# A change to a kernel

A Trainium2 kernel in Tile. Each change is traced through the code before it is run; then its result is given, and at the end why.

## The inputs

From the reference program:

~~~python
D_MODEL = 1024
BATCH = 1
SEQ = 1024
DEPTH = 2
GRID_W = 64
CTX_LEN = 256
Q_BLOCK = 128
ROPE_THETA = 10000.0
EPS = 1e-6
N_MOD = 6
MLA_HEADS = 8
MLA_NOPE = 64
MLA_ROPE = 32
MLA_V = 64
MLA_Q_RANK = 384
MLA_KV_RANK = 256
POOL_WINDOWS = (2, 4, 8, 16)
POOL_WIDTH = 512
POOL_GROUP = POOL_WIDTH // len(POOL_WINDOWS)
MIX0_IN = MLA_Q_RANK + MLA_KV_RANK + MLA_ROPE + POOL_WIDTH
MIX0_OUT = MLA_HEADS * MLA_V + POOL_WIDTH
GQA_HEADS = 8
GQA_KV_HEADS = 2
GQA_HEAD_DIM = 128
GQA_GROUP = GQA_HEADS // GQA_KV_HEADS
GQA_Q_W = GQA_HEADS * GQA_HEAD_DIM
GQA_KV_W = GQA_KV_HEADS * GQA_HEAD_DIM
D_FF = 2816
CONV_W = 3
N_EVEN = (DEPTH + 1) // 2
N_ODD = DEPTH // 2
kernel_name = 'hybrid_mla_pool_gqa_convffn_dit'
_drawn_inputs = setup_inputs
def setup_inputs(seed: int = 0) -> dict:
    key = jax.random.key(seed)
    ks = iter(jax.random.split(key, 32))
    D = D_MODEL
    def normal(shape, scale=1.0):
        return jax.random.normal(next(ks), shape, jnp.float32) * scale
    def gain(shape):
        return 1.0 + 0.05 * normal(shape)
    return {
        'x': normal((BATCH, SEQ, D)),
        'c': normal((BATCH, D)),
        'ctx': normal((BATCH, CTX_LEN, D)),
        'c_ctx': normal((D,)),
        'w_mod': normal((DEPTH, D, N_MOD * D), D ** -0.5),
        'b_mod': normal((DEPTH, N_MOD * D), 0.02),
        'mix0_w_in': normal((N_EVEN, D, MIX0_IN), D ** -0.5),
        'mla_g_q': gain((N_EVEN, MLA_Q_RANK)),
        'mla_w_uq': normal((N_EVEN, MLA_Q_RANK, MLA_HEADS * (MLA_NOPE + MLA_ROPE)), MLA_Q_RANK ** -0.5),
        'mla_g_kv': gain((N_EVEN, MLA_KV_RANK)),
        'mla_w_uk': normal((N_EVEN, MLA_KV_RANK, MLA_HEADS * MLA_NOPE), MLA_KV_RANK ** -0.5),
        'mla_w_uv': normal((N_EVEN, MLA_KV_RANK, MLA_HEADS * MLA_V), MLA_KV_RANK ** -0.5),
        'pool_w': normal((N_EVEN, len(POOL_WINDOWS), POOL_GROUP, POOL_GROUP), POOL_GROUP ** -0.5),
        'pool_scale': gain((N_EVEN, POOL_WIDTH)),
        'mix0_w_out': normal((N_EVEN, MIX0_OUT, D), MIX0_OUT ** -0.5),
        'gqa_w_in': normal((N_ODD, D, GQA_Q_W + 2 * GQA_KV_W), D ** -0.5),
        'gqa_g_q': gain((N_ODD, GQA_HEAD_DIM)),
        'gqa_g_k': gain((N_ODD, GQA_HEAD_DIM)),
        'gqa_w_out': normal((N_ODD, GQA_Q_W, D), GQA_Q_W ** -0.5),
        'ffn_w_up': normal((DEPTH, D, 2 * D_FF), D ** -0.5),
        'ffn_conv_w': normal((DEPTH, CONV_W, D_FF), CONV_W ** -0.5),
        'ffn_conv_b': normal((DEPTH, D_FF), 0.02),
        'ffn_w_down': normal((DEPTH, D_FF, D), D_FF ** -0.5),
        'g_final': gain((D,)),
    }
def setup_inputs(seed=0):
    import zlib
    import numpy as np
    out = dict(_drawn_inputs(seed))
    spreads = {}
    factors = {'ctx': 3.414,
     'mla_g_q': 8.0,
     'mla_g_kv': 5.288,
     'gqa_g_q': 8.0,
     'gqa_g_k': 8.0,
     'ffn_conv_b': 5.111}
    for name, (base, spread) in spreads.items():
        noise = np.random.default_rng([zlib.crc32(name.encode()), seed]).standard_normal(out[name].shape)
        drawn = base * np.exp(spread * noise) if base else spread * noise
        out[name] = __import__('jax').numpy.asarray(drawn.astype(out[name].dtype))
    for name, factor in factors.items():
        out[name] = (out[name] * factor).astype(out[name].dtype)
    return out
~~~

## The kernel

This version passes the check below. Parts that the changes do not touch are left out, as marked.

~~~python
import numpy as np
import concourse.bass as bass
import concourse.tile as tile
from concourse import mybir
F32 = mybir.dt.float32
F32R = mybir.dt.float32r
BF16 = mybir.dt.bfloat16
AF = mybir.ActivationFunctionType
ALU = mybir.AluOpType
AX = mybir.AxisListType
PSUM = bass.MemoryType.PSUM
D = 1024
NLAT = 1024
NCTX = 256
T = NLAT + NCTX
# ... lines 16 to 21 left out
LATE = 2
# ... lines 23 to 28 left out
def f32(ap):
    return ap.bitcast(F32)
def backbone(tc, a):
    nc = tc.nc
    V, S, P, PE, dma = nc.vector, nc.scalar, nc.gpsimd, nc.tensor, nc.sync
    live = []
    def pool(name, bufs, side, space=None):
# ... lines 36 to 40 left out
        live.append(cm)
# ... lines 42 to 52 left out
    cpool, _ = pool("const", 1, "left")
# ... lines 54 to 60 left out
    mods = [cpool.tile([128, 48, 2], F32, name=f"mod{l}") for l in (0, 1)]
    mod = {(l, w): mods[l][:, :, w] for l in (0, 1) for w in (0, 1)}
# ... lines 63 to 66 left out
    wpool, _ = pool("w", 1, "left")
    def wload(src, n=1024, p=None, tag="w", bufs=2, halves=True):
        p = p or wpool
        raw = wpool.tile([128, 1024], F32, name="raw", tag="raw", bufs=2)
        dma.dma_start(raw[:, :n], src)
        def split(act=False, later=False):
            hi, lo = [p.tile([128, 1024], F32R, name=f"w{z}", tag=tag + z if halves else tag, bufs=bufs) for z in "hl"]
            def low(eng=V):
                eng.tensor_sub(lo[:, :n], raw[:, :n], f32(hi[:, :n]))
                return hi, lo
            if act:
                S.copy(hi[:, :n], raw[:, :n])
            else:
                P.tensor_scalar(out=hi[:, :n], in0=raw[:, :n], scalar1=1.0, scalar2=0.0, op0=ALU.mult, op1=ALU.add)
            return low if later else low()
        return split
    def wsplit(src, n=1024, **kw):
        return wload(src, n, **kw)()
    def wk(w, k, m0=0, m1=128):
        return tuple(x[:, k * 128 + m0 : k * 128 + m1] for x in w)
    class Tmp:
# ... lines 88 to 91 left out
        def __call__(self, tag, n, dt=F32):
# ... lines 93 to 95 left out
            if tag in self.turn:
                p = self.turn[tag].pop(0)
                self.turn[tag].append(p)
# ... lines 99 to 103 left out
    def newton(v, ss, n, width, tmp, dst):
# ... lines 105 to 108 left out
        def rest():
            V.tensor_mul(ln, dst, dst)
            V.scalar_tensor_tensor(out=v, in0=ln, scalar=-0.5, in1=v, op0=ALU.mult, op1=ALU.mult)
            V.scalar_tensor_tensor(out=dst, in0=v, scalar=1.5, in1=dst, op0=ALU.add, op1=ALU.mult)
        return rest
    def add_squares(xs, n, tmp, eng=None, acc=None):
        for j, x in enumerate(xs):
# ... lines 116 to 123 left out
    def squares(xs, n, tmp, eng=None, acc=None):
# ... lines 125 to 129 left out
    def total(sq, n, psb):
        _, hi, lo = sq
        bank = psb("ss")[:, :n]
        PE.matmul(bank, ones, hi, start=True, stop=False)
        PE.matmul(bank, ones, lo, start=False, stop=True)
        return bank
    def rms_of(sq, n, width, tmp, psb, dst):
        newton(sq[0], total(sq, n, psb), n, width, tmp, dst)()
    def rms(xs, n, width, tmp, psb, dst):
        rms_of(squares(xs, n, tmp), n, width, tmp, psb, dst)
    def norm(xs, n, tmp, psb):
        r = tmp("r", n)
        rms(xs, n, D, tmp, psb, r)
        return r
    def modulate(xs, r, n, m, first, tmp, dsts):
        for k, (x, dst) in enumerate(zip(xs, dsts)):
            for f in modulate1(k, x, r, n, m, first, tmp, dst):
                f()
    def modulate1(k, x, r, n, m, first, tmp, dst, pool=True):
# ... lines 149 to 153 left out
        def scale():
            t.append(tmp("y" if k % 2 == 0 else "z", n))
# ... lines 156 to 171 left out
    rowp, _ = pool("row", 1, "left")
# ... lines 173 to 182 left out
    def load_silc(tile_of):
        sil = []
        for w in (0, 1):
            sil.append(tile_of(f"silc{w}"))
# ... lines 187 to 192 left out
    def mod_cols(l, n, k, whos, wm=None):
        i = n * 8 + k
        wm = wm or mod_load(l, n, k)
        for j, w in enumerate(whos):
# ... lines 197 to 216 left out
        if (mt, c) not in raws:
# ... lines 218 to 222 left out
    def low_of(mts, c):
# ... lines 224 to 226 left out
        else:
            t = [low_tile(F32R).rearrange("p (i n) -> p i n", i=2) for _ in mts]
# ... lines 229 to 233 left out
    def alloc_h(p, c, bufs):
        n = CH[c][1]
        if n == 512:
            return [tuple(p.tile([128, 512], F32R, name="h", tag="h", bufs=bufs) for _ in "hl") for _ in range(8)]
        res = []
        for _ in range(4):
            t = [p.tile([128, 2, 256], F32R, name="h", tag="h", bufs=bufs) for _ in "hl"]
# ... lines 241 to 243 left out
    def psb(name="b"):
        return ps.tile([128, 512], F32, name=name, tag="b", bufs=8)
    xp, close_xp = pool("xin", 1, "right")
    tmp = Tmp(xp, x=2, y=2, z=2, hi=2, lo=2, r=2, mrow=1)
    xin, H = {}, {}
    win = {}
    order = [4, 5, 6, 7, 8, 9, 3, 2, 1, 0]
    def getw(i, **kw):
        if i < len(order) and order[i] not in win:
            win[order[i]] = wload(a["win0"][order[i]], **kw)
    def split(mt):
        if mt in win and callable(win[mt]):
            win[mt] = win[mt](mt not in (4, 5, 6))
# ... lines 257 to 271 left out
    def mm_part(mt, c):
        b = psb()[:, : CH[c][1]]
        mm3(b, [(wk(win[mt], k), H[c][k]) for k in range(8)])
# ... lines 275 to 277 left out
    def load_x(c):
        c0, n = CH[c]
        xin[c] = []
        for k in range(8):
# ... lines 282 to 287 left out
            if c == 1 and k > 3:
                xin[c].append(hp.tile([128, 512], F32, name="xin", tag="h", bufs=40))
                dma.dma_start(xin[c][k], a["xl"][k, :, c0 : c0 + n])
                continue
# ... lines 292 to 294 left out
            xin[c].append(t)
    def load_mod(n, half):
        res = []
        for k in range(8):
            res.append(hp.tile([128, 512], F32, name="wn", tag="h", bufs=40))
            dma.dma_start(res[-1], a["wmodn"][n, half, k])
        return res
    def mod_rows(ws):
        b = psb("mod")[:2]
# ... lines 304 to 308 left out
    def mod_turn(n, half, t, one):
        b = psb("turn")
        for m in range(4):
            PE.transpose(b[:, 2 * m : 2 * m + 2], t[:, m * 128 : m * 128 + 128], ident[:2, :2])
        i = n * 8 + half * 4
# ... lines 314 to 346 left out
    getw(0)
    getw(1)
# ... lines 349 to 352 left out
    rms_of(sq, 512, D, tmp, psb, r)
# ... lines 354 to 358 left out
    split(4)
    split(5)
    getw(2, p=xp, tag="w", bufs=1)
# ... lines 362 to 365 left out
    def parts(mts, c, ks, banks):
        for k in ks:
            for mt in mts:
                if mt not in banks:
                    banks[mt] = psb()[:, : CH[c][1]]
                mm3(banks[mt], [(wk(win[mt], k), H[c][k])], first=k == 0, last=k == 7)
# ... lines 372 to 378 left out
    split(6)
# ... lines 380 to 382 left out
    ss2 = total(sq2, 256, psb)
# ... lines 384 to 392 left out
    ss1 = total(sq1, 512, psb)
# ... lines 394 to 406 left out
    tp, close_tp = pool("ta", 1, "right")
    tmp = Tmp(tp, x=3, y=2, hi=2, lo=2, r=1)
    edge = tp.tile([128, 4, 16], F32, name="edge")
    dma.dma_start(edge, a["edge"])
    rt = tp.tile([128, 2, NLAT], F32, name="rt")
    dma.dma_start(rt, a["rt"])
    d_qr = tc.dram_tile([4, 128, T], F32, name="d_qr")
    d_kr = tc.dram_tile([2, 32, T], F32, name="d_kr")
    d_po = tc.dram_tile([4, 2, 128, T], F32, name="d_po")
    jobs = [(0, n, k) for n in (2, 3) for k in range(8)]
    ph = tp.tile([128, 512], F32R, name="ph")
    pl = tp.tile([128, 512], F32R, name="pl")
    class LowRank:
# ... lines 420 to 423 left out
        def sum(self):
            self.ss = total(self.sq, self.n, psb)
        def root(self):
            self.r = tmp("r", self.n)
            self.rest = newton(self.sq[0], self.ss, self.n, self.width, tmp, self.r)
        def apply(self):
            self.rest()
            parts = low_of(self.mts, self.c)
            for i, (x, (hi, lo)) in enumerate(zip(self.xs, parts)):
# ... lines 433 to 436 left out
    def rope_eo(e, o, c, dst, rows, keep, eng=P):
        c0, n = CH[c]
        if c < 2:
            cs, sn = rt[:rows, 0, c0 : c0 + n], rt[:rows, 1, c0 : c0 + n]
            res = []
            for x, y, op in ((e, o, ALU.subtract), (o, e, ALU.add)):
# ... lines 443 to 446 left out
                res.append(r)
        else:
            res = [e, o]
        def rest():
            ps = [[t[:rows] for t in tmp.pair(n)] for _ in res]
            for r, (hi, _) in zip(res, ps):
                S.copy(hi, r)
            for i, (r, (hi, lo)) in enumerate(zip(res, ps)):
                V.tensor_sub(lo, r, f32(hi))
                dma.dma_start(dst(i, 0), f32(hi[:keep]))
                dma.dma_start(dst(i, 1), f32(lo[:keep]))
        return rest
    class PoolOut:
# ... lines 460 to 467 left out
        def product(self, c):
            self.b[c] = psb()[:, : CH[c][1]]
            mm3(self.b[c], [(wk((ph, pl), self.g), self.x[c])])
# ... lines 471 to 479 left out
    def qk(j, bank):
        res = []
        for x, (src, k0, nk) in enumerate(((Q, 0, 3), (KV, 3, 2))):
            for c in (2, 0, 1):
                def piece(x=x, src=src, k0=k0, nk=nk, c=c):
                    c0, n = CH[c]
                    b = bank()[:, :n]
                    mm3(b, [(wk(wqk[j], k0 + k), low[src[k], c]) for k in range(nk)])
                    for i in (0, 1):
# ... lines 489 to 493 left out
                        if x == 0 and c == 2:
                            for z, t in enumerate((hi, lo)):
                                dma.dma_start(f32(t[64:80, :]), d_qr[z, h * 16 : h * 16 + 16, :])
                                dma.dma_start(f32(t[80:96, :]), d_qr[2 + z, h * 16 : h * 16 + 16, :])
                res.append(piece)
        return res
    def window(mt):
        prow = prows[mt]
        wd = WINDOWS[mt]
        cur, step = prow, 1
        while step < wd:
            h0 = 1 if step == 1 else step // 2
            nxt = row(1, name="psum")
            if step == 1:
# ... lines 508 to 512 left out
            cur, step = nxt, step * 2
        def rest():
            for s0, n in ((PADL, NLAT), (PADC, NCTX)):
                V.tensor_mul(cur[:, s0 : s0 + 8], cur[:, s0 : s0 + 8], edge[:, mt, 0:8])
                V.tensor_mul(cur[:, s0 + n - 8 : s0 + n], cur[:, s0 + n - 8 : s0 + n], edge[:, mt, 8:16])
                V.scalar_tensor_tensor(
                    out=prow[:, s0 : s0 + n], in0=cur[:, s0 : s0 + n], scalar=1.0 / wd, in1=prow[:, s0 : s0 + n],
                    op0=ALU.mult, op1=ALU.subtract,
                )
        return rest
    def mod_stream(n):
        b = [psb("mod")[:2] for _ in (0, 1)]
        def step(k):
            w = wpool.tile([128, 1024], F32, name="wn", tag="raw", bufs=2)
            dma.dma_start(w, a["wmodg"][n, k])
            for h in (0, 1):
                PE.matmul(b[h], scol[:, k, :], w[:, h * 512 : h * 512 + 512], start=k == 0, stop=k == 7)
# ... lines 530 to 534 left out
        return [lambda k=k: step(k) for k in range(8)] + [end]
    jobs = [(0, 3, k) for k in range(8)]
    loaded = []
    def bg():
        if loaded:
            loaded.pop(0)()
        if jobs:
            j = jobs.pop(0)
            wm = mod_load(*j, tp)
            loaded.append(lambda: mod_cols(*j, (0, 1), wm))
    in_order = tc.manual_schedule(engines=ENGINES)
    in_order.__enter__()
    getw(3)
    split(7)
    getw(4)
# ... lines 550 to 554 left out
    k0.root()
    split(8)
    k1 = LowRank(KV, 256, GKV, 1)
    b = mm_part(7, 2)
    getw(5)
    k0.apply()
    evac(7, 2, b)
    k2.root()
# ... lines 563 to 566 left out
    k1.root()
    evac(7, 1, b)
    praw = wpool.tile([128, 1024], F32, name="raw", tag="raw", bufs=2)
    dma.dma_start(praw[:, :512], a["pw"])
    part(8, 0)
    split(9)
# ... lines 573 to 577 left out
    getw(6)
    q0.sum()
    q2.sum()
    q0.root()
# ... lines 582 to 587 left out
    q2.root()
    q1.sum()
    b2 = mm_part(9, 2)
    split(3)
    q2.apply()
    q1.root()
    getw(7)
# ... lines 595 to 600 left out
    def steps(n=1):
        for _ in range(n):
            stream.pop(0)()
    fs = {}
    def eo(c):
        c0, n = CH[c]
        xs = [low[mt, c] for mt in Q]
        e, o = psb()[:, :n], psb()[:, :n]
# ... lines 609 to 614 left out
    split(2)
# ... lines 616 to 625 left out
    weo = wload(a["weo"], 768)
# ... lines 627 to 634 left out
    getw(8)
# ... lines 636 to 640 left out
    split(1)
# ... lines 642 to 647 left out
    getw(9)
# ... lines 649 to 652 left out
    po[3].product(0)
    po[3].parts(1)
    po[3].product(2)
# ... lines 656 to 659 left out
    split(0)
    po[3].product(1)
# ... lines 662 to 669 left out
    wqk[0] = wload(a["wqk"][0], 640)
# ... lines 671 to 674 left out
    po[2].product(0)
    po[2].parts(1)
    po[2].product(2)
# ... lines 678 to 682 left out
    po[2].product(1)
    evac(0, 2, b)
    wv = wload(a["wuv"])
# ... lines 686 to 696 left out
    heads = [[[kqp.tile([128, T], F32R, name=f"{x}{i}{z}") for z in "hl"] for x in "qk"] for i in range(3)]
    for _, k in heads:
        for z in (0, 1):
            dma.dma_start(f32(k[z][64:96, :]), d_kr[z])
    fill = qk(0, psb)
    fill.pop(0)()
    fill.pop(0)()
    wv = wv(True)
    po[1].product(0)
    po[1].parts(1)
    po[1].product(2)
    po[1].out(0)
    fill.pop(0)()
    po[1].product(1)
# ... lines 711 to 713 left out
    fill.pop(0)()
# ... lines 715 to 717 left out
    fill.pop(0)()
    po[0].product(0)
    po[0].parts(1)
    po[0].product(2)
    po[0].out(0)
    fill.pop(0)()
    po[0].product(1)
# ... lines 725 to 731 left out
    d_al = tc.dram_tile([3, 128, T], F32, name="d_al")
    class Attn:
        def __init__(self, p, psp, half, prob):
            self.p, self.ps, self.half, self.prob = p, psp, half, prob
            self.now, self.exps, self.early, self.units, self.late, self.fill = 0, [], [], [], [], []
        def bank(self, tag="S"):
            return self.ps.tile([128, 512], F32, name=tag, tag=tag, bufs={"S": 4, "T": 3}[tag])
        def slot(self, scores=None):
# ... lines 740 to 744 left out
            if self.exps and self.exps[0][0] < self.now:
                _, n, f = self.exps.pop(0)
                f()
                if n < 512 and self.exps and self.exps[0][0] < self.now and self.exps[0][1] < 512:
                    self.exps.pop(0)[2]()
            for f in todo:
                f()
            first = self.units.pop(0)[1]() if self.units and self.units[0][0]() else None
            if len(self.late) >= LATE or (first is None and self.late):
                self.late.pop(0)()
            if first:
                self.late.append(first)
            if self.fill:
                self.fill.pop(0)()
        def flush(self):
            while self.exps or self.early or self.units or self.late:
                self.slot()
        def stage(self, qat, kh, kl, q0, lat, sc, *weigh):
# ... lines 763 to 768 left out
            for pieces in plan:
                def scores(pieces=pieces):
                    t = self.bank()
                    todo = []
                    for n, (i, kc) in enumerate(pieces):
# ... lines 774 to 779 left out
                        todo.append(lambda r=rows[i], o=o, kc=kc: r.piece(o, kc))
# ... lines 781 to 783 left out
        class Row:
            def __init__(self, at, i, n, scale, neg):
                self.at, self.i, self.n, self.scale, self.neg = at, i, n, scale, neg
                self.parts, self.ready = [], None
                self.mx = at.p.tile([128, 4], F32, name="mx", tag="mx", bufs=8)
                self.sm = at.p.tile([128, 4], F32, name="sm", tag="sm", bufs=8)
                self.p = None
            def piece(self, s, kc):
                mx, n, at = self.mx, self.n, self.at
                j = len(self.parts)
                self.parts.append((s, kc))
# ... lines 795 to 799 left out
                if isinstance(self.neg, float):
# ... lines 801 to 804 left out
                for j, (s, kc) in enumerate(parts):
                    at.exps.append((at.now, s.shape[-1], lambda s=s, kc=kc, j=j: self.exp(s, kc, j)))
            def exp(self, s, kc, j):
                if self.p is None:
                    self.p = self.at.prob()
                o = self.p[:, kc : kc + s.shape[-1]] if self.n > 1 else self.p
                S.activation(o, s, AF.Exp, scale=self.scale, bias=self.mx[:, 3:4], accum_out=self.sm[:, j : j + 1])
                if j == self.n - 1:
                    self.at.early.append(self.normalise)
            def normalise(self):
# ... lines 815 to 819 left out
                self.ready = self.at.now
        def weigh(self, rows, kts, pv, done):
            out = []
            n = len(kts)
            def ready():
                return all(r.ready and r.ready + LAG <= self.now for r in rows)
            for u in range(0, n, 2):
                def first(u=u):
                    tb = self.bank("T")
# ... lines 829 to 832 left out
                    hi, lo = self.half("th"), self.half("tl")
                    S.copy(hi, tb)
                    V.tensor_sub(lo, tb, f32(hi))
                    def second():
                        if u == 0:
                            out.append(self.ps.tile([128, 256], F32, name="pv", tag="pv", bufs=1))
                        for j in (0, 1):
# ... lines 840 to 842 left out
                            for x, (st, mv) in enumerate(ops):
# ... lines 844 to 847 left out
                self.units.append((ready, first))
    def vpart(t, bank):
        t0 = t % 4 * 128
        b = bank()
        mm3(b, [(tuple(x[:, t0 : t0 + 128] for x in low[KV[k], t // 4]), tuple(x[:, k * 512 : k * 512 + 512] for x in wv)) for k in range(2)])
# ... lines 853 to 858 left out
    for t in range(NV):
        vpart(t, psb)
# ... lines 861 to 863 left out
    ring = [row(0, name="p")] + [row(1, name="p") for _ in (0, 1)] + [ap.tile([128, T], F32, name=f"p{i}") for i in (0, 1)]
    def prob():
        ring.append(ring.pop(0))
        return ring[-1][:, :T]
    at = Attn(ap, psS, lambda name: ap.tile([128, 512], F32R, name=name, tag=name, bufs=LATE + 1), prob)
# ... lines 869 to 871 left out
    at.fill += [lambda t=t: vpart(t, lambda: at.bank("T")) for t in range(NV, 10)]
    for h in range(8):
# ... lines 874 to 879 left out
        elif j < 3:
            at.fill += qk(j + 1, lambda: at.bank("T"))
        def pv(t, h=h):
            return (vt[t][:, h, :],)
        def done(q0, last, i=i, j=j):
            def f(out):
# ... lines 886 to 891 left out
                if last and i == 1 and j < 3:
                    dma.dma_start(d_al[j], al[:, :T])
# ... lines 894 to 897 left out
        for q0 in (0, 256, 1024, 512, 768):
            if q0 == 1024:
                at.stage(qat, *ks, q0, False, lambda i: (SC0, -SC0), (8, 9), pv, done(q0, False))
            else:
                at.stage(qat, *ks, q0, True, lambda i: (SC0, -SC0), range(10), pv, done(q0, q0 == 768))
    at.flush()
# ... lines 904 to 908 left out
    xlp, _ = pool("x", 1, "left")
    xl = [xlp.tile([128, NLAT], F32, name=f"x{k}") for k in range(8)]
    keep, close_keep = pool("keep", 1, "right")
    silc = load_silc(lambda name: keep.tile([128, D], F32, name=name, tag="wx", bufs=2))
    xc = keep.tile([128, 2048], F32, name="xc", tag="xc").rearrange("p (k n) -> p k n", k=8)
# ... lines 914 to 922 left out
    def psb(name="b"):
        return ps.tile([128, 512], F32, name=name, tag="b", bufs=8)
    def project(ws, groups, ops, l, first, ks):
        jobs = [(g, mt) for g in range(len(groups)) for mt in range(8)]
        got = {0: first}
        def get(i):
            if i < len(jobs) and i not in got:
                got[i] = wsplit(ws[jobs[i][1]])
        for i, (g, mt) in enumerate(jobs):
            for q, c in enumerate(groups[g]):
                n = CH[c][1]
                b = psb()[:, :n]
# ... lines 935 to 959 left out
    tmp = Tmp(np_, x=3, y=2, z=1, hi=1, lo=1)
    H = {}
    KS = (0, 2, 1, 4, 3, 6, 5, 7)
    class Norm:
# ... lines 964 to 976 left out
        def split(self):
            self.sq = (self.acc,) + tmp.pair(self.n)
            S.copy(self.sq[1], self.acc)
            V.tensor_sub(self.sq[2], self.acc, f32(self.sq[1]))
        def total(self):
            self.ss = total(self.sq, self.n, psb)
        def root(self):
            self.r = tmp("r", self.n)
            self.rest = newton(self.acc, self.ss, self.n, D, tmp, self.r)
# ... lines 986 to 989 left out
        def mods(self, between=(), pool=True, ks=range(8)):
            between = list(between)
            a, b, c = zip(*[self.mod(k, pool) for k in ks])
            if not pool:
                for k in range(len(ks) + 1):
                    for f in (a[k : k + 1] + b[k : k + 1] + (c[k - 1 : k] if k else ())):
                        f()
                return
            plan = [a[0], a[1], b[0], 0, c[0], b[1], a[2], c[1], b[2], a[3], 0, c[2], a[4], 0, b[4], b[3], c[4], c[3], a[5], a[6], 0, b[6], 0, c[6], b[5], c[5], a[7], 0, 0, b[7], c[7]]
            for f in plan:
                if f:
                    f()
                elif between:
                    between.pop(0)()
            for f in between:
                f()
    def normed(l, c, first):
        H[c] = alloc_h(hp, c, HB)
        n = CH[c][1]
        modulate(xs_of(c), norm(xs_of(c), n, tmp, psb), n, mod[l, 1 if c == 2 else 0], first, tmp, H[c])
    for g, mt in project(a["wout0"], ((0, 2), (1,)), A, 0, w0out, (4, 5, 6, 7, 0, 1, 2, 3)):
# ... lines 1011 to 1015 left out
    def ffn(l, chunks, mods, finish):
# ... lines 1017 to 1030 left out
        mods = list(mods)
        for f in range(NF):
# ... lines 1033 to 1038 left out
            def gate(c):
                n = CH[c][1]
                b = psb("g")[:, :n]
                mm3(b, [(wk(W[f, 0], k), H[c][k]) for k in range(8)])
                S.copy(g[:, G0[c] : G0[c] + n], b)
            def upper(c):
                n = CH[c][1]
                us[c] = psb("u")[:, :n]
# ... lines 1047 to 1065 left out
            def product(c, d, c0=None, n=None, b=None):
                if n is None:
                    c0, n = CH[c]
                b = psb("d")[:, :n] if b is None else b
                mm3(b, [(wk(W[e, 2], d), tuple(x[:, c0 : c0 + n] for x in acts[e])) for e in (f - 1, f)])
                def update():
                    x = xc[:, d, :] if c == 2 else xl[d][:, c0 : c0 + n]
                    m = mod[l, 1 if c == 2 else 0]
                    V.scalar_tensor_tensor(out=x, in0=b, scalar=m[:, 40 + d : 41 + d], in1=x, op0=ALU.mult, op1=ALU.add)
                return update
            if f == NF - 1:
                finish(gate, upper, conv, mix, lambda: down(f), product, lambda _, n: fp.tile([128, 1284], F32, name="sq", tag="g", bufs=2)[:, :n])
# ... lines 1078 to 1086 left out
            for _ in range(4):
                if mods:
                    mod_cols(*mods.pop(0))
            if f % 2 == 1:
                for c in chunks:
                    for d in range(8):
                        product(c, d)()
# ... lines 1094 to 1096 left out
    wx = {}
    regions = []
    def finish0(gate, upper, conv, mix, down, product, spare):
        regions.append(tc.manual_schedule(engines=ENGINES))
        regions[-1].__enter__()
        down()
        wx["q0"] = wload(a["win1"][0], p=keep, tag="wx", halves=False)
        gate(0)
        gate(1)
        conv(0)
        upper(0)
        wx["q0"] = wx["q0"]()
        wx["v0"] = wload(a["wv1"][0])
        mix(0)
        upper(1)
        wx["v1"] = wload(a["wv1"][1])
        conv(1)
        mix(1)
        for c in (0, 2, 1):
            norms[c] = Norm(1, c, 0)
        n0, n2, n1 = norms[0], norms[2], norms[1]
        for d in range(8):
            product(0, d)()
            n0.add()
        gate(2)
        upper(2)
        n0.split()
        conv(2)
        wx["v0"] = wx["v0"](True, True)(P)
        ups = [product(1, d) for d in range(3)]
        n0.total()
        mix(2)
        tables("natural_log_exp_and_others", False)
        n0.root()
        ups += [product(1, d) for d in range(3, 8)]
        for f in ups[:4]:
            f()
        wx["v1"] = wx["v1"](True, True)(P)
        n0.rest()
        for d in range(0, 8, 2):
            b = psb("d")
            fs = [product(2, d + i, b=b[:, i * 256 : i * 256 + 256]) for i in (0, 1)]
            ups.append(lambda fs=fs: [f() for f in fs])
        n0.mods(ups[4:])
    mods1 = [(0, 5, k, (0, 1)) for k in range(8)] + [(1, n, k, (0, 1) if n < 2 else (0,)) for n in range(6) for k in range(8)]
    ffn(0, (0, 1, 2), mods1, finish0)
    vp, close_vp = pool("v1", 1, "left")
    v1 = [None] * 10
    def v1_of(t):
        if v1[t] is None:
            v = vp.tile([128, 512], F32R, name=f"v1{t}", tag={4: "hi", 5: "lo", 6: "y", 7: "z"}.get(t, f"v{t}"))
            v1[t] = v[:, :256], v[:, 256:]
        return v1[t]
    rq, nrq = (vp.tile([128, 8, 8], F32, name=n) for n in ("rq", "nrq"))
    tp, close_tp = pool("tb", 1, "right")
    tmp.also(vp, "hi", "lo", "y", "z")
    rc = tp.tile([128, NLAT], F32, name="rc")
    rs = tp.tile([128, NLAT], F32, name="rs")
    dma.dma_start(rc, a["rc"])
    dma.dma_start(rs, a["rs"])
    k1 = [[row(g, F32R, f"k1{g}{h}") for h in "hl"] for g in (0, 1)]
    qtiles = {}
    def q_of(h, c):
        c0, n = CH[c]
        if h in (2, 3):
            if h not in qtiles:
                qtiles[h] = keep.tile([128, NLAT], F32, name="q", tag="wx", bufs=2)
            return qtiles[h][:, c0 : c0 + n]
        if h < 2:
            if 0 not in qtiles:
                qtiles[0] = keep.tile([128, 2048], F32, name="q", tag="xc")
            return qtiles[0][:, c0 + h * 1024 :][:, :n]
        if (h, c) not in qtiles:
            qtiles[h, c] = hp.tile([128, 512], F32, name="q", tag="h", bufs=HB)
        return qtiles[h, c]
    def rope1(b, c, gcol, dst, n):
        c0 = CH[c][0]
        t = tmp("y", n)
        V.scalar_tensor_tensor(out=t, in0=b, scalar=cols[:, gcol : gcol + 1], in1=rc[:, c0 : c0 + n], op0=ALU.mult, op1=ALU.mult)
        for d0 in (0, 64):
            s0 = 64 - d0
            V.scalar_tensor_tensor(
                out=dst[d0 : d0 + 64], in0=b[s0 : s0 + 64], scalar=cols[s0 : s0 + 64, gcol : gcol + 1],
                in1=rs[s0 : s0 + 64, c0 : c0 + n], op0=ALU.mult, op1=ALU.mult,
# ... lines 1181 to 1190 stand in the diff
        mm3(b, [(wk(win[mt], k), H[c][k]) for k in ks], first=ks[0] == 0, last=ks[-1] == 7)
        return b
    class Key:
        def __init__(self, g, c, b):
            self.g, self.c, self.b, self.n = g, c, b, CH[c][1]
            self.sq = squares([b], self.n, tmp)
        def middle(self):
            n = self.n
            ss, self.r = total(self.sq, n, psb), tmp("r", n)
            self.rest = newton(self.sq[0], ss, n, 128, tmp, self.r)
            self.t = tmp("z", n)
            if self.c < 2:
                rope1(self.b, self.c, G1K, self.t, n)
        def end(self):
            c0, n = CH[self.c]
            t = self.t
            self.rest()
            if self.c < 2:
                V.tensor_mul(t, t, self.r)
            else:
                V.scalar_tensor_tensor(out=t, in0=self.b, scalar=cols[:, G1K : G1K + 1], in1=self.r, op0=ALU.mult, op1=ALU.mult)
            hi, lo = (x[:, c0 : c0 + n] for x in k1[self.g])
            S.copy(hi, t)
            V.tensor_sub(lo, t, f32(hi))
    ssq = {}
    class Query:
        def __init__(self, h, c, b):
            self.h, self.c, self.b = h, c, b
            sq, (hi, lo) = tmp("y", 512), tmp.pair(512)
            S.activation(sq, b, AF.Square)
            P.tensor_scalar(out=hi, in0=sq, scalar1=1.0, scalar2=0.0, op0=ALU.mult, op1=ALU.add)
            V.tensor_sub(lo, sq, f32(hi))
            self.sq = hi, lo
        def middle(self):
            h, i = self.h, (self.h // 4, self.c)
            if i not in ssq:
                ssq[i] = psb("ssq")
            st = sel[:, 112 - 16 * h : 240 - 16 * h]
            for z, x in enumerate(self.sq):
                PE.matmul(ssq[i], st, x, start=h % 4 == 0 and z == 0, stop=h % 4 == 3 and z == 1)
            rope1(self.b, self.c, G1Q, q_of(h, self.c), 512)
        def end(self):
            if (self.h, self.c) == (3, 1):
                for c in (0, 1):
                    r = roots(0, c)
                    later.append(lambda c=c, r=r: scales(0, c, r, psb))
    wv = wx["v0"], wx["v1"]
    def values(ts, ks, banks, bank=lambda: psb("v")):
        c = ts[0] // 4
        for k in ks:
            for t in ts:
                if t not in banks:
                    banks[t] = bank()[:, :256]
                t0 = t * 128 - CH[c][0]
                mm3(banks[t], [(tuple(x[:, t0 : t0 + 128] for x in H[c][k]), tuple(x[:, (k % 4) * 256 : (k % 4) * 256 + 256] for x in wv[k // 4]))], first=k == 0, last=k == 7)
    def keep_values(ts, banks):
        for t in ts:
            hi, lo = v1_of(t)
            S.copy(hi, banks[t])
            V.tensor_sub(lo, banks[t], f32(hi))
    def roots(g, c):
        r, v = f32(half("r")), f32(half("v"))
        newton(v, ssq.pop((g, c)), 512, 128, tmp, r)()
        return r
    def scales(g, c, r, bank):
        b = bank()
        for i in range(4):
            PE.transpose(b[:, i * 128 : i * 128 + 128], r[:, i * 128 : i * 128 + 128], ident)
        x, y = (t[:, 4 * c : 4 * c + 4, 4 * g : 4 * g + 4] for t in (rq, nrq))
        S.activation(x, b.rearrange("p (i h z) -> p i h z", i=4, z=16)[:, :, 4 * g : 4 * g + 4, 0], AF.Copy, scale=128 ** -0.5)
        P.tensor_scalar(out=y, in0=x, scalar1=-1.0, scalar2=1.0, op0=ALU.mult, op1=ALU.mult)
    def half(name):
        return hp.tile([128, 512], F32R, name=name, tag="h", bufs=HB)
    n0, n2, n1 = norms[0], norms[2], norms[1]
# ... lines 1265 to 1272 stand in the diff
    b = product(0, 0, range(6))
# ... lines 1274 to 1289 stand in the diff
        last, started = started, None
        if last:
            last.middle()
        if pending:
            mt, c, b = pending.pop(0)
# ... lines 1295 to 1363 stand in the diff
    close_ps()
    close_tp()
    close_n()
    ap, close_ap = pool("att1", 1, "right")
    psS, close_psS = pool("psS1", 1, None, PSUM)
    at = Attn(ap, psS, half, lambda: ap.tile([128, T], F32, name="p", tag="p", bufs=5))
    A = {c: [None] * 8 for c in (0, 1)}
    qs = {}
    def qsplit(h):
        qs[h] = [wpool.tile([128, NLAT], F32R, name=f"q{z}", tag=f"w{z}", bufs=2) for z in "hl"]
        def piece(c):
            hi, lo = (x[:, 512 * c : 512 * c + 512] for x in qs[h])
            P.tensor_scalar(out=hi, in0=q_of(h, c), scalar1=1.0, scalar2=0.0, op0=ALU.mult, op1=ALU.add)
            V.tensor_sub(lo, q_of(h, c), f32(hi))
        return [lambda: piece(0), lambda: piece(1)]
    def vfill(t):
        b = {}
        values((t,), range(8), b, lambda: at.bank("T"))
        keep_values((t,), b)
    at.fill += [lambda t=t: vfill(t) for t in (6, 7)]
    at.fill += [lambda c=c: scales(1, c, rB[c], lambda: at.bank("T")) for c in (0, 1)]
    for h in range(8):
        g = h // 4
        for q0 in (0, 256, 512, 768):
            if q0 == 512:
                if h < 7:
                    at.fill += qsplit(h + 1)
                else:
                    w1out = wsplit(a["wout1"][0])
            def done(out, h=h, c=q0 // 512, o=q0 % 512):
                if A[c][h] is None:
                    A[c][h] = (half("oh"), half("ol"))
                hi, lo = (x[:, o : o + 256] for x in A[c][h])
                t = f32(half("vo")[:, :256])
                S.copy(t, out)
                P.tensor_scalar(out=hi, in0=t, scalar1=1.0, scalar2=0.0, op0=ALU.mult, op1=ALU.add)
                P.tensor_sub(lo, t, f32(hi))
            def pv(t, g=g):
                return tuple(x[:, g * 128 : g * 128 + 128] for x in v1[t])
            def qat(q, h=h):
                if h == 0:
                    return tuple(x[:, q % 512 : q % 512 + 128] for x in q0s[q // 512])
                return tuple(x[:, q : q + 128] for x in qs[h])
            def sc(i, h=h, t=q0 // 128):
                return rq[:, t + i, h : h + 1], nrq[:, t + i, h : h + 1]
            at.stage(qat, *k1[g], q0, True, sc, range(10), pv, done)
    at.flush()
    regions[-1].__exit__(None, None, None)
    close_psS()
    close_ap()
    close_vp()
    close_keep()
    ps, close_ps = pool("pse", 1, None, PSUM)
    def psb(name="b"):
        return ps.tile([128, 512], F32, name=name, tag="b", bufs=8)
    np_, close_n = pool("n2", 1, "right")
    tmp = Tmp(np_, x=2, y=2, z=2, hi=1, lo=1, r=1)
    for g, mt in project(a["wout1"], ((0,), (1,)), A, 1, w1out, range(8)):
        if mt == 7:
            normed(1, g, 3)
    def finish1(gate, upper, conv, mix, down, product, spare):
        regions.append(tc.manual_schedule(engines=ENGINES))
        regions[-1].__enter__()
        down()
        gate(0)
        gate(1)
        conv(0)
        upper(0)
        upper(1)
        mix(0)
        conv(1)
        mix(1)
        tables("natural_log_exp_and_others", False)
        pieces = ((0, 512), (512, 256), (768, 256))
        late = None
        for c0, n in pieces:
            acc = tmp("x", n)
            for d in range(8):
                product(None, d, c0, n)()
                x = xl[d][:, c0 : c0 + n]
                if d == 0:
                    S.activation(acc, x, AF.Square)
                else:
                    sq = tmp("y", n)
                    S.activation(sq, x, AF.Square)
                    (V if d > 5 else P).tensor_add(acc, acc, sq)
                if d == 3 and late:
                    late()
                    late = None
            hi, lo = tmp.pair(n)
            S.copy(hi, acc)
            V.tensor_sub(lo, acc, f32(hi))
            def late(c0=c0, n=n, sq=(acc, hi, lo)):
                r = tmp("r", n)
                newton(sq[0], total(sq, n, psb), n, D, tmp, r)()
                for k in range(8):
                    x = xl[k][:, c0 : c0 + n]
                    V.scalar_tensor_tensor(out=x, in0=x, scalar=cols[:, GFIN + k : GFIN + k + 1], in1=r, op0=ALU.mult, op1=ALU.mult)
                    dma.dma_start(a["y"][k, :, c0 : c0 + n], x)
        late()
        regions[-1].__exit__(None, None, None)
    ffn(1, (0, 1), (), finish1)
    while live:
        live.pop().__exit__(None, None, None)
# ... lines 1468 to 1470 left out
def _columns(v):
    return v.reshape(-1, 128).T
def _rope(dim):
# ... lines 1474 to 1479 left out
    return np.cos(ang).T, np.sin(ang).T
def layout(i):
    i = {k: np.asarray(v) for k, v in i.items()}
    r = {}
    r["xl"] = i["x"][0].T.reshape(8, 128, NLAT)
    r["xc"] = i["ctx"][0].T.reshape(8, 128, NCTX).transpose(1, 0, 2)
# ... lines 1486 to 1506 left out
    r["win1"] = _tiles(w[:, :1280].reshape(D, 10, 128)[:, :, perm].reshape(D, 1280))
    r["wv1"] = w[:, 1280:].reshape(2, 4, 128, 256).transpose(0, 2, 1, 3).reshape(2, 128, 1024)
# ... lines 1509 to 1519 left out
    for g, wd in enumerate(WINDOWS):
# ... lines 1521 to 1546 left out
~~~

## The check

Each version is built for the chip and then run in the instruction-level simulator with its race detector on. The run must end, and the outputs must be finite and agree with the reference within bounds. A version can fail by a data race, a semaphore race, a deadlock, NaN or inf, wrong values, a read of memory that it has not written, or a refusal by the build. The simulator fills memory that was never written with NaN and refuses most reads of bytes that still belong to an earlier tile. Tile gives a tile its slot at its first write; tiles of one tag take their slots in the order in which the code first writes them, while other ready work may be reordered; a deadlock over slots is found when the kernel is built.

## Change 1, to the kernel above

~~~diff
--- before.py
+++ after.py
@@ -1181,10 +1181,16 @@
             )
         P.tensor_add(dst, dst, t)
     win = {0: wx["q0"]}
-    def getw(i):
-        win[i] = wload(a["wv1"][int(i[1])] if isinstance(i, str) else a["win1"][i])
-    def split(i):
+    wnext = [1, 2, 8, 3, 9, "v0", "v1", 4, 5, 6, 7, "V0", "V1"]
+    loads = list(wnext)
+    def getw():
+        if loads:
+            i = loads.pop(0)
+            win[i] = wload(a["wv1"][int(i[1])] if isinstance(i, str) else a["win1"][i])
+    def split():
+        i = wnext.pop(0)
         win[i] = win[i](True, True)(P)
+        getw()
     def product(mt, c, ks=range(8), b=None):
         if b is None:
             b = psb("qk")[:, : CH[c][1]]
@@ -1265,8 +1271,8 @@
     bv = {}
     pending = []
     values(range(4), KS, bv)
-    getw(8)
-    getw(9)
+    getw()
+    getw()
     for _ in range(8):
         n1.add(V)
     n1.split()
@@ -1274,16 +1280,21 @@
     n1.total()
     product(0, 0, range(6, 8), b)
     pending.append((0, 0, b))
-    split(8)
+    split()
     n1.root()
-    split(9)
+    split()
     keep_values(range(4), bv)
     n1.rest()
-    pending.append((8, 0, product(8, 0)))
+    pending.append((1, 0, product(1, 0)))
     n1.mods([lambda: n2.add(V)] * 8)
     n2.split()
-    pending.append((9, 0, product(9, 0)))
+    pending.append((2, 0, product(2, 0)))
     pending.append((0, 1, product(0, 1, KS)))
+    n2.total()
+    n2.root()
+    pending.append((1, 1, product(1, 1)))
+    n2.rest()
+    n2.mods(pool=False)
     started, later = None, []
     def step():
         nonlocal started
@@ -1295,69 +1306,45 @@
             started = Key(mt - 8, c, b) if mt > 7 else Query(mt, c, b)
         if last:
             last.end()
-    def job(mt, c):
+    jobs = [(2, 1), (8, 2), (3, 0), (8, 0), (8, 1), (3, 1), (9, 2), (9, 0), (9, 1), "v"] + [(h, c) for h in range(4, 8) for c in (0, 1)]
+    free = 1
+    for i, job in enumerate(jobs):
+        if job == "v":
+            bv = {}
+            split()
+            wv = win["v0"], win["v1"]
+            values((8, 9), range(4), bv)
+            split()
+            values((8, 9), range(4, 8), bv)
+            step()
+            keep_values((8, 9), bv)
+            free = 1
+            continue
+        mt, c = job
         b = product(mt, c, range(4))
         if pending:
             step()
+        for _ in range(free):
+            split()
         product(mt, c, range(4, 8), b)
         pending.append((mt, c, b))
         while later:
             later.pop(0)()
         step()
-    n2.total()
-    n2.root()
-    pending.insert(0, pending.pop(1))
-    step()
-    b = product(8, 1, range(4))
-    n2.rest()
-    step()
-    product(8, 1, range(4, 8), b)
-    pending.append((8, 1, b))
-    n2.mods(pool=False)
-    win[1] = wload(a["win1"][1], p=keep, tag="wx", halves=False)
-    job(9, 1)
-    split(1)
-    getw("v0")
-    job(8, 2)
-    job(9, 2)
-    split("v0")
-    getw("v1")
-    job(1, 0)
-    split("v1")
-    getw(2)
-    getw(3)
-    job(1, 1)
-    bv = {}
-    wv = win["v0"], win["v1"]
-    values((8, 9), range(8), bv)
-    step()
-    keep_values((8, 9), bv)
-    split(2)
-    split(3)
-    getw(4)
-    getw(5)
-    after = {3: (4, 6), 4: (5, 7), 5: (6, "v0"), 6: (7, "v1"), 7: ("v0", None)}
-    for h in range(2, 8):
-        job(h, 0)
-        if h in after:
-            i, j = after[h]
-            split(i)
-            if j:
-                getw(j)
-        job(h, 1)
+        free = int(all(x == "v" or x[0] != mt for x in jobs[i + 1 :]))
     while pending:
         step()
     last = started
-    wv = [win["v0"]] * 2
+    split()
+    wv = [win["V0"]] * 2
     q0s = {c: (half("qh"), half("ql")) for c in (0, 1)}
     for c in (0, 1):
         hi, lo = q0s[c]
         S.copy(hi, q_of(0, c))
         V.tensor_sub(lo, q_of(0, c), f32(hi))
-    split("v1")
     values((4, 5), range(4), bv)
     last.middle()
-    wv = [win["v0"], win["v1"]]
+    wv = [win["V0"], win["V1"]]
     values((4, 5), range(4, 8), bv)
     rB = {c: roots(1, c) for c in (0, 1)}
     keep_values((4, 5), bv)
~~~

### Trace

1. Hunks in order.
 - Hunk 1: `getw` and `split` take no argument and walk `wnext`/`loads` (13 names). Every split uses `wpool` tags `wh`/`wl` (2 slots each), and each load uses `raw` (2 slots).
 - Hunk 2: two initial `getw()` calls, which load 1 and 2.
 - Hunk 3: splits 1 and 2; heads (1,0), (2,0), (0,1), (1,1) are queued; all of `n2` runs before the first `step`.
 - Hunk 4: a job table with `free` replaces `job`, the `keep` load of `win[1]` and the `after` table. The values for tiles 8 and 9 move behind (9,1).
 - The end of hunk 4: the last `split()` and the names `V0`/`V1`.

2. Are there as many splits as names? Two come before the table. Then (2,1) splits 8, (8,2) splits 3, (3,1) splits 9, (9,2) splits v0, "v" splits v1 and 4, (4,0) splits 5, (5,0) splits 6, (6,0) splits 7, (7,0) splits V0, and the tail splits V1. That is 2+4+2+4+1 = 13, as many as `wnext` holds. `if loads:` covers the last two `getw()` calls.

3. Weight slots. Call the two pairs A and B; after `values(range(4), KS, bv)` both old value weights are dead.
 - 1 goes to A and 2 to B. 8 takes A after `product(1, 1)`. 3 takes B after (2,1).
 - 9 takes A during (3,1), with (8,1) complete. v0 takes B during (9,2), with (3,1) complete.
 - v1 takes A after (9,1). 4 takes B after the `range(4)` half of the values, 5 takes A, 6 B, 7 A, V0 B and V1 A.
 Each overwrite comes after the last matmul of the old weights in program order. `int(i[1])` gives 0 or 1 for both spellings. `raw` never holds more than two waiting loads, and each new DMA follows the `raw` reads of the split before it.

4. Does the query tile for head 2 collide with `q0` in tag `wx`? `product(0, 1, KS)` is issued before any `step`, so the old readers precede the `q_of(2, c)` write. The `xc` tag is first rewritten by `q_of(0, 0)` in the second `step`, after `n2.mods(pool=False)`, the last norm work on `xc`. Both close there.

5. PSUM has 8 slots of tag `b`. Before the table: four `bv` banks, (0,0) and n1's sum make 6. Later, four pending plus n2's sum plus (1,1) make 6.
 - Job (2,1): five pending plus its own bank is 6. The middle of (0,0) adds `ssq[0,0]`, giving 7, and frees (0,0).
 - Job (8,2) peaks at 7. In job (3,0), the middle of (0,1) adds `ssq[0,1]` for 7.
 - From (8,0) on the count reaches at most 6.
 Eight banks suffice. The heads for c=0 arrive as 0,1,2,3 and for c=1 as 0,1,2,3, so each `ssq` group starts with h=0 and stops with h=3. Each owns a whole bank, so no other group's start clears its bits, which the Trainium skill's PSUM page says happens at bank × quadrant granularity.

6. Is `H[2]` written before use? `n2.mods` fills it before job (8,2). `H[1]` is filled by `n1.mods` before `product(0, 1, KS)`. Yes for both.

7. Who else takes tag `h`? `roots` does: `r, v = f32(half("r")), f32(half("v"))`, twice, from `Query.end` at `(self.h, self.c) == (3, 1)`. When does that end fall now?
 - After (2,1): started (1,0), pending (2,0),(0,1),(1,1),(2,1).
 - After (8,2): started (0,1). After (3,0): started (2,1), pending (8,2),(3,0).
 - After (8,0): started (3,0), pending (8,0). After (8,1): started (8,1), pending empty.
 - Job (3,1): pending is empty, so only the trailing `step` runs; it starts (3,1).
 - Job (9,2): the trailing `step` runs the middle of (3,1), starts Key (9,2), then runs `last.end()` of (3,1), so both `roots(0, c)`.

8. Tag `h` occupancy there. `alloc_h` gives 16 tiles of [128,512] for c=0, 16 for c=1 and 4×2 = 8 for c=2: 40 together.
 - `H[0]` is still to be read by (9,0) and (4..7,0), and `H[1]` by (9,1), (4..7,1) and values 4 to 7.
 - `H[2]` is still to be read by `values((8, 9), ...)` at "v", three jobs later.
 So all 40 are live while four more are asked for. The old code ran `values((8, 9), range(8), bv)` before head 2 began, so eight slots were free by the time (3,1) ended.

9. Is there slack in `HB`? Its definition is left out. The earlier pool writes `bufs=40` for the same tag.
 - Later printed demand fits 40. Old tail: `H[0]` and `H[1]` (32) plus eight query tiles, with `H[0]` freed by the time `q0s` asks for four. Attention with h=7: `A` 32, th/tl about 6, vo one or two.
 - Nothing before the change is shown needing more than 40.
 - Rough space per partition: w 24 KiB, x 32, keep 16, the norm tmp at least 16, v1 20, tb 8, rows about 20, h 80. That is already over 210 KiB, so spare 2 KiB slots look unlikely. The exact total cannot be formed.

10. If `HB` is 40, can the wait resolve? The region is in manual order. The first write of `r` or `v` comes from `newton`, whose first lines are left out; it works with `ln`, next to a log/exp table load, so ScalarE is the likely writer.
 - Behind it on ScalarE stand the `S.copy` of the v1 split and the `S.activation`/`S.copy` work of later heads and keys.
 - The second values half needs that v1 split.
 - Even the first half sits on TensorE behind the `total` of Key (9,0), whose squares are issued after the roots.
 - `H[0]` and `H[1]` need the splits of 4 to 7, later still.
 Thus no `h` slot is released before the blocked write, and the blocked write holds up the releases: a cycle over slots.

11. Remaining places. Key→Query, Query→Key, Key→Key and Query→Query all keep the middle, start, end order of `step`, so the `hi`/`lo` pair is consumed before the next pair. The tail has `last` = (7,1), and `vfill` uses V0/V1 before `qsplit(1)` takes their slots. `S.copy` and the GpSimd `tensor_sub` touch SBUF only, so no GpSimd operand lies in PSUM.

12. Weighing. Weight slots, banks and names all close. What remains is the moved release of `H[2]` against the `half` tiles of `roots`. With 40 slots the cycle exists on every schedule and would be found at the build; only a hidden `HB` of a few more would save it. The forecast is a deadlock over tag `h`.

Verdict before the run: it deadlocks (chance of passing: 27 in 100).

### Result

The version deadlocked.

~~~text
DeadlockException: Deadlock detected!
Tile v_15821 (needed by I-15822, InstActivation from kernel.py::105) is waiting for a slot of tag 'h' of pool 'h' (bufs=40); all of that tag's slots are held by h_14930, h_14931, h_14932, h_14933, h_14934, h_14935, h_14936, h_14937, h_14938, h_14939, h_14940, h_14941, h_14942, h_14943, h_14944, h_14945, h_15228, h_15229, h_15230, h_15231, h_15232, h_15233, h_15234, h_15235, h_15236, h_15237, h_15238, h_15239, h_15240, h_15241, h_15242, h_15243, h_15393, h_15394, h_15395, h_15396, h_15397, h_15398, h_15399, h_15400.
Tile raw_15953 (needed by I-15954, InstDMACopy from kernel.py::71) is waiting for a slot of tag 'raw' (without tag= or offset=, a tile's tag is its name) of pool 'w' (bufs=2); all of that tag's slots are held by raw_15736, raw_15793.
If the tiles on a line above must be live at the same time, raise bufs= for their tag or give some of them another tag.
  line 1530, in kernel: nc = build(arrays)
  line 1524, in build: with tile.TileContext(nc) as tc:
~~~

## Trying a fix

Step 10 of the trace found this cycle, with the holders of step 8. `v_15821` is the `v` of `roots`; the 40 holders are `H[0]`, `H[1]` and `H[2]`. `raw_15953` waits behind it. `roots(0, c)` must follow the "v" values, which free eight slots.

~~~diff
--- before.py
+++ after.py
@@ -1237,8 +1237,5 @@
             rope1(self.b, self.c, G1Q, q_of(h, self.c), 512)
         def end(self):
-            if (self.h, self.c) == (3, 1):
-                for c in (0, 1):
-                    r = roots(0, c)
-                    later.append(lambda c=c, r=r: scales(0, c, r, psb))
+            pass
     wv = wx["v0"], wx["v1"]
     def values(ts, ks, banks, bank=lambda: psb("v")):
@@ -1319,4 +1316,7 @@
             step()
             keep_values((8, 9), bv)
+            for c in (0, 1):
+                r = roots(0, c)
+                later.append(lambda c=c, r=r: scales(0, c, r, psb))
             free = 1
             continue
~~~

The last reads of `H[2]` now precede `roots(0, c)`: eight slots are free and four are asked for. Job (4,0) runs `scales`, so those four return before the later query tiles need them. The two `ssq` banks live longer, but with two value banks, Key (9,1) and its sum the count is 6 of 8. A later fault that the deadlock hid, or a left-out line of `newton`, remains the risk. Chance of passing: 81 in 100.

The patched version passed the check.

The run confirms the cure: both waits are gone and the bank count held. It was not run on a chip. The patch gives up the overlap of `roots(0, c)` with jobs (9,0) and (9,1), and keeps the job table and the load order. "`roots(0, c)` must follow the "v" values" is too strong: giving `r` and `v` slots outside tag `h`, in `roots`, would be another place to mend if the space allows.

## Why change 1 failed

The deciding rule is in the message: a tile waits until a slot of its tag is free. In a manually ordered region, the instructions that would free a slot must not stand behind that wait. Before the change, `values((8, 9), range(8), bv)` ran before head 2, so the chunk 2 slots were free when `Query.end` reached `roots`.

On a chip. The build stops while the instructions are being ordered, so no program exists and nothing reaches a chip.

The trace in hindsight. The forecast was right. Steps 7, 8 and 10 decided it, and they hold. Recounting the steps, the 13 splits and the PSUM peak of 7 agrees with the code.

Step 9 inferred `HB` from the earlier `bufs=40`, because its definition is left out; the message confirms 40. Its guess that spare 2 KiB slots look unlikely rests on a rough sum, and nothing printed settles it.

Step 10 guessed ScalarE as the first writer from left-out lines of `newton`; `InstActivation` confirms it. The trace did not foresee the second waiting line, on `raw`. It named no second fault, and the patched version showed none.

To carry over. When jobs are reordered in a manually ordered region, find each last reader and each first write of a full tag that moved, helper tiles inside a callback such as `roots` included. Check that no last reader stands behind a first write that needs one of the slots it frees, neither on its own engine nor through what it waits for.
